# A change to a kernel

A Trainium2 kernel in raw Bass. Each change is traced through the code before it is run; then its result is given, and at the end why.

## The inputs

From the reference program:

~~~python
D_MODEL = 1024
BATCH = 1
SEQ = 256
DEPTH = 2
DEC_BATCH = 8
DEC_SEQ = 1
PAST_LEN = 2048
PAGE_SIZE = 128
HEAD_DIM = 64
MIX_WIDTH = D_MODEL
X_HEADS = 4
X_WIDTH = X_HEADS * HEAD_DIM
TOK_WIDTH = MIX_WIDTH - X_WIDTH
N_MEM = 256
M_HEADS = 8
M_HEAD_DIM = TOK_WIDTH // M_HEADS
CONV_W = 4
MLSTM_CHUNK = 64
N_Q = TOK_WIDTH // HEAD_DIM
N_KV = 4
GROUP = N_Q // N_KV
KV_WIDTH = N_KV * HEAD_DIM
CMP_STRIDE = 16
CMP_LEN = 2 * CMP_STRIDE
SLC_BLOCK = 64
N_SEL = 16
WINDOW = 512
Q_BLOCK = 128
D_FF = 2816
N_EXPERTS = 8
TOP_K = 2
E_FF = 7 * D_MODEL // 4
N_A = (DEPTH + 1) // 2
N_B = DEPTH // 2
A_IN = 4 * TOK_WIDTH + 2 * M_HEADS + X_WIDTH
B_IN = TOK_WIDTH + 6 * KV_WIDTH + 3 * N_Q + X_WIDTH
RMS_EPS = 1e-6
NEG = -1e30
BIG = 1e9
kernel_name = 'hybrid_mlstm_nsa_memory_decoder_step'
~~~

The reference program's inputs, by name, type and shape:

~~~text
x_prompt: float32 [1, 256, 1024]
x_sample: float32 [8, 1, 1024]
cache_mem_k: float32 [2, 8, 256, 4, 64]
cache_mem_v: float32 [2, 8, 256, 4, 64]
state_mlstm_C: float32 [1, 8, 8, 96, 96]
state_mlstm_n: float32 [1, 8, 8, 96]
state_mlstm_m: float32 [1, 8, 8]
state_mlstm_conv: float32 [1, 8, 3, 1536]
cache_nsa: float32 [1, 160, 128, 4, 4, 64]
cache_nsa_win: float32 [1, 8, 512, 2, 4, 64]
page_table: int32 [8, 16]
mem_prompt: float32 [1, 256, 1024]
norm_mix: float32 [2, 1024]
norm_mem: float32 [2, 1024]
norm_ffn: float32 [2, 1024]
norm_final: float32 [1024]
w_mem_kv: float32 [2, 1024, 512]
w_in_a: float32 [1, 1024, 3344]
b_gate_a: float32 [1, 16]
conv_a: float32 [1, 4, 1536]
head_norm_a: float32 [1, 768]
w_in_b: float32 [1, 1024, 2596]
b_gate_b: float32 [1, 36]
w_cmp1: float32 [1, 2, 2048, 64]
w_cmp2: float32 [1, 2, 64, 64]
pe_cmp: float32 [1, 2, 32, 64]
w_out: float32 [2, 1024, 1024]
w_ffn_gu: float32 [1, 1024, 5632]
w_ffn_d: float32 [1, 2816, 1024]
w_router: float32 [1, 1024, 8]
w_moe_gu: float32 [1, 8, 1024, 3584]
w_moe_d: float32 [1, 8, 1792, 1024]
~~~

## The kernel

This version passes the check below. Parts that the changes do not touch are left out, as marked.

~~~python
from contextlib import ExitStack
import numpy as np
import concourse.bass as bass
from concourse import mybir
F32 = mybir.dt.float32
F32R = mybir.dt.float32r
I32 = mybir.dt.int32
ALU = mybir.AluOpType
ACT = mybir.ActivationFunctionType
AX = mybir.AxisListType
P = 128
D = 1024
KT = D // P
TP, TS = 256, 8
NT = TP + TS
HD = 64
MH, MD = 8, 96
TOK = MH * MD
NQ, NKV, GRP = 12, 4, 3
NMEM = 256
XH = 4
# ... lines 22 to 26 left out
CST = 16
NSEG = PAST // CST
NCMP = NSEG - 1
NBLK = PAST // 64
NSEL = 16
EPS = 1e-6
FAR = 1e30
SLOPES = [float(np.float32(2.0) ** np.float32(-8.0 * (h + 1) / NQ)) for h in range(NQ)]
RING = 3
# ... lines 36 to 44 stand in the diff
    "proj_ev": (("woa_ev", 8), ("bq_ev", 6), ("bkv_ev", 9), ("wob_ev", 8)),
    "turn_ev": (("set_ev", 17), ("cvo_ev", 4), ("kd_ev", 8), ("kn_ev", 2), ("om_ev", 6), ("ur_lo", 6)),
    "once_dve": tuple((n, 1) for n in (
        "pre0", "mt_s", "bd0", "qk_done", "n_s", "bd", "hsq", "ms_q0", "ms_d0", "ms_p0", "ms_pte0", "mixm0", "u_split0",
        "bg_ev", "ms_q1", "ms_d1", "ms_p1", "ms_pte1", "mixm1", "qr_ev", "pc_d0", "pc_w", "pc_oe", "q12", "pc_d",
# ... lines 50 to 56 left out
    "once_act": (("ms_e0", 1), ("gates", 3), ("ms_e1", 1), ("pc_e0", 1), ("pc_te", 1), ("pc_e", 1),
# ... lines 58 to 67 left out
GUC, GUJ, GUK = 448, 4, 2
# ... lines 69 to 121 left out
def _cmp_prompt_arrays():
# ... lines 123 to 125 left out
    bias = -np.where(d >= 0, d, FAR) * np.array(SLOPES)[:, None]
# ... lines 127 to 132 left out
def bc(ap, axis, n):
    v = ap.unsqueeze(axis)
    shape = list(v.shape)
    shape[axis] = n
    return v.broadcast_to(tuple(shape))
def chunk_list(I):
# ... lines 139 to 143 left out
    def std(name, read, w, c0, c1, kt=KT):
        add(name, read, (0, P, (kt, c1 - c0), kview(w, c0, c1)))
    wa, wb, wo, wm = I["w_in_a"][0], I["w_in_b"][0], I["w_out"], I["w_mem_kv"]
    std("mkv0", ("mkv_mm", 2), wm[0], 0, 512)
    std("gxa", ("g_mm", 3), wa, 3072, 3344)
    for c in range(8):
        read = (("qk_mm", 4 * c + 4), ("v_mm", 3 * (c - 4) + 3), ("o_mm", 4 * (c - 6) + 4))[(c >= 4) + (c >= 6)]
        std(("q", "k", "v", "o")[c // 2] + str(c % 2), read, wa, 384 * c, 384 * c + 384)
    for m in range(4):
        sl = slice(256 * m, 256 * m + 256)
# ... lines 154 to 156 left out
    for j in range(DFF // 256):
        gu = I["w_ffn_gu"][0]
        add(f"gu{j}", ("ff_mm", 2 * j + 2), (0, P, (KT, 256), kview(gu, 256 * j, 256 * j + 256)),
            (KT * 256, P, (KT, 256), kview(gu, DFF + 256 * j, DFF + 256 * j + 256)))
# ... lines 161 to 171 stand in the diff
class Ring:
    def __init__(self, ch):
        self.at, loads = {}, [0] * RING
        for n, (name, _, dmas) in enumerate(ch):
# ... lines 176 to 178 left out
def build(nc, I, O):
    ctx = ExitStack()
    with ctx:
# ... lines 182 to 189 left out
        def S(name):
            name = STAGE.get(name, (name,))[0]
            if name not in sems:
                sems[name] = ctx.enter_context(nc.semaphore(name))
            return sems[name]
        def done(name, n=1):
            sem, before = STAGE.get(name, (name, 0))
            return S(sem), before + n
        bank = [ctx.enter_context(nc.psum_tensor(f"bank{i}", [P, 512], F32)) for i in range(8)]
# ... lines 199 to 216 left out
        uT, uT_r = sb_split("uT", [P, KT, NT])
# ... lines 218 to 222 left out
        mkv = sb("mkv", [P, 2, 512])
        mkT = sb("mkT", [P, 2, NMEM])
        xq = sb("xq", [P, 2, NT])
        mixm = sb("mixm", [P, 2, NT])
        small = sb("small", [P, 512])
# ... lines 228 to 230 left out
        def area(*shape, base=arena):
            n = int(np.prod(shape[1:]))
            a = top[0]
            top[0] += n
            assert top[0] <= nfree, (top[0], nfree)
            v = base[0:shape[0], a:a + n]
            if len(shape) > 2:
                names = "abcd"[:len(shape) - 1]
                v = v.rearrange(f"p ({' '.join(names)}) -> p {' '.join(names)}",
                                **{x: s for x, s in zip(names[:-1], shape[1:-1])})
            return v
# ... lines 242 to 250 left out
        sq = area(P, KT, NT)
# ... lines 252 to 380 left out
        kvS = area(TS, 6, 256)
# ... lines 382 to 388 left out
        perow = area(32, P)
        w2 = area(HD, 2, HD)
        vcp = area(P, NKV, HD)
        kcp2 = area(P, NKV, 16)
        hconst = area(HD, 2)
        pec = area(P, 2, CST)
# ... lines 395 to 397 left out
        qT = area(P, 6, NT)
        w1 = area(P, 2, 8, 2, HD)
        b_work = place()
        mem_u_b = area(P, KT, NMEM)
        top[0] = b_work
        pm_b = area(P, 2, NMEM)
        pmT_b = area(P, 2, 2, P)
# ... lines 405 to 413 stand in the diff
        sc = area(P, 3, 2, TP)
        pT = area(P, 2, 4, P)
        cmpt = area(P, 2, 2, NQ, 16)
        assert place() <= slc0 + CST * 512
        top[0] = slc0 + CST * 512
        x_place = place()
        xts = (ring[:, 1, SLOT // 2:SLOT], uT.rearrange("p k n -> p (k n)")[:, 0:SLOT // 2], area(P, SLOT // 2))
        xt0 = xts[2][:, 0:1024].rearrange("p (k n) -> p k n", k=2)
        hb = area(HD, 2, 512)
        hs = area(P, 2, 512)
        hs, kc = hs[0:HD], hs[HD:P]
# ... lines 425 to 450 left out
        kvP = area(P, 2, 6, 256)
# ... lines 452 to 491 left out
            def link(ins, name=None, signal=True):
                if not signal:
                    return
                s = name or own
                counts[s] = counts.get(s, 0) + 1
                ins.then_inc(S(s), 1)
                eng.wait_ge(*done(s, counts[s]))
# ... lines 499 to 507 left out
        MEMPLACES = [(pm_a, pmT_a, mks_a, mvs_a, mksT_a, xqz_a, pms_a, pmsT_a),
# ... lines 509 to 516 left out
        def gate_up(mm, signal, j, low):
            c0 = (j % 2) * P
# ... lines 519 to 537 left out
        def mem_turn(pe, tr, L):
            pe.wait_ge(S("mkv_ev"), 3 * L + 2)
            for j in range(2):
                for i in range(2):
                    m = tr(bank[5][:, NMEM * j + P * i:NMEM * j + P * i + P], mkv[:, i, P * j:P * j + P], P)
            m.then_inc(S(f"mkT_mm{L}"), 1)
# ... lines 544 to 548 left out
                link(V.tensor_copy(mkv[:, i, :], bank[5 + i][:, :]), "mkv_ev")
        def mem_turn_dve(dve, link, V, L):
            dve.wait_ge(*done(f"mkT_mm{L}"))
            link(V.tensor_copy(mkT.rearrange("p j n -> p (j n)"), bank[5][:, :]), "mkv_ev")
        def mem_store(pool, store, L):
            pool.wait_ge(S("mkv_ev"), 3 * L + 2)
# ... lines 555 to 558 left out
        def mem_load(pool, load, L):
# ... lines 560 to 562 left out
            mks, mvs = MEMPLACES[L][2:4]
            load("ld_mks", mks, I["cache_mem_k"][L].rearrange("b (p r) h d -> p b r (h d)", r=2))
            load("ld_mvs", mvs, I["cache_mem_v"][L].rearrange("b (p r) h d -> p b r (h d)", r=2))
        def mem_attend(pe, mm, tr, L, between=None):
            pm, pmT, mks, mvs, mksT, xqz, pms, pmsT = MEMPLACES[L]
            o = 8 * L
            def scores(n):
                h, i = n // 2, n % 2
                r = slice(64 * (h % 2), 64 * (h % 2) + 64)
                if n >= 2:
                    pe.wait_ge(S("ma_e"), o + n - 1)
                mm(bank[n % 2][:, 0:NMEM], xq[r, h // 2, P * i:P * i + P], mkT[r, h // 2, :]).then_inc(S("ma_s"), 1)
            def turn(n):
                pe.wait_ge(S("ma_p"), o + n + 1)
                if n >= 2:
                    pe.wait_ge(S("ma_pt"), o + n - 1)
                for t in range(2):
                    m = tr(bank[2 + n % 2][:, P * t:P * t + P], pm[:, n % 2, P * t:P * t + P], P)
                m.then_inc(S("ma_t"), 1)
            def values(n):
                h = n // 2
                pe.wait_ge(S("ma_pt"), o + n + 1)
                if n >= 2:
                    pe.wait_ge(S("ma_oe"), o + n - 1)
                for t in range(2):
                    m = mm(bank[4 + n % 2][:, 0:P], mkv[:, t, 256 + P * (h // 2):256 + P * (h // 2) + P],
                           pmT[:, n % 2, t, :], t == 0, t == 1)
                m.then_inc(S("ma_o"), 1)
# ... lines 591 to 599 left out
            pe.wait_ge(S("ld_mks"), 16 * L + 16)
            pe.wait_ge(*done(f"ms_q{L}"))
            pe.wait_ge(S("ma_oe"), o + 8)
            def turn_keys(b):
                if b >= 2:
                    pe.wait_ge(S("ms_k"), o + b - 1)
                for j in range(2):
                    for r in range(2):
                        m = tr(bank[b % 2][:, 256 * j + P * r:256 * j + P * r + P], mks[:, b, r, P * j:P * j + P], P)
                m.then_inc(S("ms_t"), 1)
            turn_keys(0)
            for b in range(TS):
                if b + 1 < TS:
                    turn_keys(b + 1)
                pe.wait_ge(S("ms_k"), o + b + 1)
# ... lines 615 to 617 left out
                m.then_inc(S("ms_s"), 1)
# ... lines 619 to 621 left out
            pe.wait_ge(S("ms_k"), o + 8)
# ... lines 623 to 626 left out
            pe.wait_ge(S("ld_mvs"), 16 * L + 16)
# ... lines 628 to 634 left out
        def mem_attend_dve(dve, link, V, L):
            pm, pmT, mks, mvs, mksT, xqz, pms, pmsT = MEMPLACES[L]
            o = 8 * L
            st = small[:, 0:64]
# ... lines 639 to 642 left out
            def maximum(n):
                dve.wait_ge(S("ma_s"), o + n + 1)
                link(V.tensor_reduce(st[:, 4 * (n % 2):4 * (n % 2) + 1], bank[n % 2][:, 0:NMEM], AX.X, ALU.max, negate=True), "ma_mx")
            def out(n):
                h, i = n // 2, n % 2
                r = slice(64 * (h % 2), 64 * (h % 2) + 64)
                dve.wait_ge(S("ma_o"), o + n + 1)
                link(V.tensor_copy(mixm[r, h // 2, P * i:P * i + P], bank[4 + n % 2][r, 0:P]), "ma_oe")
            maximum(0)
            maximum(1)
            for n in range(8):
                dve.wait_ge(S("ma_e"), o + n + 1)
                link(V.reciprocal(st[:, 4 * (n % 2) + 2:4 * (n % 2) + 3], st[:, 4 * (n % 2) + 1:4 * (n % 2) + 2]))
                link(V.tensor_scalar(pm[:, n % 2, :], pm[:, n % 2, :], st[:, 4 * (n % 2) + 2:4 * (n % 2) + 3], None, ALU.mult), "ma_p")
                dve.wait_ge(S("ma_t"), o + n + 1)
                link(V.tensor_copy(pmT[:, n % 2, :, :].rearrange("p t n -> p (t n)"), bank[2 + n % 2][:, 0:256]), "ma_pt")
# ... lines 659 to 663 left out
            for i in range(4):
                dve.wait_ge(S("ms_s"), o + 2 * i + 2)
                link(V.tensor_copy(pms[:, 2 * i:2 * i + 2, :].rearrange("p b n -> p (b n)"), bank[4 + i][0:XH, :]))
            mx, sm = small[0:XH, 64:72], small[0:XH, 72:80]
# ... lines 668 to 676 left out
            ov = bank[1][:, 0:32].rearrange("p (b c) -> p b c", b=TS)
            for h in range(XH):
                r = slice(64 * (h % 2), 64 * (h % 2) + 64)
                link(V.tensor_copy(mixm[r, h // 2, TP:NT], ov[r, :, 2 * (h // 2) + h % 2]), f"mixm{L}" if h == XH - 1 else None)
        def mem_attend_act(act, link, f, L):
            pm, pmT, mks, mvs, mksT, xqz, pms, pmsT = MEMPLACES[L]
            o = 8 * L
            st = small[:, 0:64]
            for n in range(8):
                act.wait_ge(S("ma_mx"), o + n + 1)
                if n >= 2:
                    act.wait_ge(S("ma_t"), o + n - 1)
                link(f(pm[:, n % 2, :], bank[n % 2][:, 0:NMEM], ACT.Exp, bias=st[:, 4 * (n % 2):4 * (n % 2) + 1],
                       accum_out=st[:, 4 * (n % 2) + 1:4 * (n % 2) + 2]), "ma_e")
            for b in range(TS):
                act.wait_ge(S("ms_t"), o + b + 1)
                if b >= 2:
                    act.wait_ge(S("ms_s"), o + b - 1)
# ... lines 695 to 700 stand in the diff
            mem_project(mm, w, 1, 0)
# ... lines 702 to 729 stand in the diff
            for k in range(KT):
                mm(bank[2][0:TS, 64:100], uT[:, k, TP:NT], w[:, k, 0:36], k == 0, k == KT - 1)
            for c in range(3):
# ... lines 733 to 744 stand in the diff
                    pe.wait_ge(*done("kd_ev", n - 1))
# ... lines 746 to 762 stand in the diff
            compress_prompt_pe(pe, mm, tr)
            pe.wait_ge(*done("qr_ev"))
            compress_keys(pe, mm, 0)
            compress_values(pe, mm, 0)
            pe.wait_ge(*done("kd_ev", 8))
            pe.wait_ge(S("kve"), 1)
            for i in range(2):
                for h in range(NQ):
                    r, a = slice(64 * (h % 2), 64 * (h % 2) + 64), 16 * (NQ * i + h)
                    m = mm(bank[5 + h % 2][:, a:a + 15], qT[r, h // 2, P * i:P * i + P], kcp2[r, h // GRP, 0:15])
# ... lines 773 to 778 left out
            for r in range(GRP):
                for a in range(8):
                    m = mm(bank[5 + r][:, HD * a:HD * a + HD], pcT3[32 * r:32 * r + 15, a, :], vcp[32 * r:32 * r + 15, a % 4, :])
            m.then_inc(S("pc_o"), 1)
            pe.wait_ge(*done("pc_oe"))
            def scores(n):
                h, i = n // 2, n % 2
                g, nk, r = h // GRP, P * (i + 1), slice(64 * (h % 2), 64 * (h % 2) + 64)
                q = qT[r, h // 2, P * i:P * i + P]
                if n:
                    pe.wait_ge(S("ps"), n)
                if n >= 2:
                    pe.wait_ge(S("p_oe"), n - 1)
                mm(bank[5][:, 0:nk], q, kdup[r, 0, g, 0:nk])
                mm(bank[5][:, TP:TP + nk], q, kdup[r, 1, g, 0:nk]).then_inc(S("p_s"), 1)
# ... lines 794 to 802 left out
            def values(n):
                h, i = n // 2, n % 2
                g = h // GRP
                pe.wait_ge(S("p_te"), n + 1)
                if n + 1 < 2 * NQ:
                    pe.wait_ge(S("ps"), n + 2)
                for br in range(2):
                    for t in range(i + 1):
                        m = mm(bank[5][:, HD * br:HD * br + HD], pT[:, n % 2, 2 * br + t, :],
                               kvP[:, t, 3 + 2 * br, HD * g:HD * g + HD], t == 0, t == i)
                m.then_inc(S("p_o"), 1)
# ... lines 814 to 824 left out
            for j in range(6):
# ... lines 826 to 829 left out
                m.then_inc(S("om_mm"), 1)
# ... lines 831 to 840 left out
            m.then_inc(S("pct"), 1)
# ... lines 842 to 847 left out
            def turn(n):
                b, c, j, keys = key_rows(n)
                if n % 10 == 0:
                    pe.wait_ge(S(f"ld_g{b % 3}"), 256 * (b // 3 + 1))
                if n % 10 == 8:
                    pe.wait_ge(S(f"ld_win{b % 2}"), 16 * (b // 2 + 1))
                if n >= 2:
                    pe.wait_ge(S("kt_e"), n - 1)
                for r in range(4):
                    m = tr(bank[n % 2][:, P * r:P * r + P], keys[:, r, :], P)
                m.then_inc(S("kt_t"), 1)
            def scores_s(b):
# ... lines 860 to 931 left out
            for m_ in range(KT):
# ... lines 933 to 936 left out
                c0 = (m_ % 2) * P
# ... lines 938 to 940 left out
                m.then_inc(S("wob_mm"), 1)
# ... lines 942 to 949 left out
            for n in range(6):
# ... lines 951 to 954 left out
                m.then_inc(S("ur_mm"), 1)
# ... lines 956 to 1040 left out
            for i in range(3):
# ... lines 1042 to 1044 left out
                m.then_inc(S("xr_mm"), 1)
# ... lines 1046 to 1055 left out
        def piece(t, o, r):
            q, j = t // 2 % 2, t % 2
            src = bank[t % 2][HD * o:HD * o + HD, :].rearrange("p (n i r) -> p r i n", i=8, r=2)[:, r, :, :]
            dst = flat(t)[HD * r:HD * r + HD, :].rearrange("p (i g n) -> p i g n", i=8, g=NKV)
            return dst[:, :, 2 * j + o, 32 * q:32 * q + 32], src
        def piece0(n, o, r):
            kd, j = n // 2, n % 2
            src = bank[n % 2][HD * o:HD * o + HD, 0:TP].rearrange("p (n i r) -> p r i n", i=8, r=2)[:, r, :, :]
            dst = xt0[HD * r:HD * r + HD, kd, :].rearrange("p (i g n) -> p i g n", i=8, g=NKV)
# ... lines 1065 to 1082 left out
        def compress_pe(pe, mm, tr, beside):
            def turn(t):
                c, h, kd = phase(t)
                q, j = t // 2 % 2, t % 2
                if t % 8 == 0:
                    pe.wait_ge(S(f"ld_c{h}"), 128 * c)
                for part in range(2):
                    pe.wait_ge(S(f"xe{part}"), 4 + t - 1)
                for n in range(4):
                    a = 256 * kd + P * j
                    m = tr(bank[t % 2][:, P * n:P * n + P], gat[:, h, 4 * q + n, a:a + P], P)
                m.then_inc(S("ct"), 1)
# ... lines 1095 to 1122 left out
        def compress_keys(pe, mm, c):
# ... lines 1124 to 1129 left out
            mm(bank[7][0:HD, 0:NKV * nv], w2[:, 0, :], hs[:, 0, 0:NKV * nv]).then_inc(S("kv2"), 1)
# ... lines 1131 to 1219 left out
        def compress_act(act, link, f, beside):
            for t in range(STEPS):
# ... lines 1222 to 1224 left out
                for r in range(2):
                    link(f(*piece(t, 0, r), ACT.Copy), "xe0", r == 1)
# ... lines 1227 to 1231 left out
                beside(t)
            compress_second(act, link, f, TS, 0)
            compress_second(act, link, f, TS, 1)
        def compress_gelu(act, link, f, c):
            nv = (TP // CST if c == 0 else NSEG) - 1
            for kd in range(2):
                act.wait_ge(S("hs"), 2 * c + kd + 1)
                o = hs[:, kd, 0:NKV * nv]
                link(f(o, o, ACT.Gelu_apprx_tanh, bias=hconst[:, kd:kd + 1]), "ge" if kd else None)
        def layer_b_dve(dve, link, V, norm):
            dve.wait_ge(S("ma_o"), 8)
# ... lines 1243 to 1276 stand in the diff
            q4 = qrow.rearrange("p (g r d) -> p g r d", g=NKV, r=GRP)
            for br in range(2):
                link(V.tensor_tensor(qprod.rearrange("p (g r d) -> p g r d", g=NKV, r=GRP), q4,
                                     bc(kvS[:, 2 + 2 * br, :].rearrange("p (g d) -> p g d", g=NKV), 2, GRP), ALU.mult))
                link(V.tensor_reduce(new_s[:, br, :], qprod.rearrange("p (h d) -> p h d", h=NQ), AX.X, ALU.add, negate=True))
# ... lines 1282 to 1291 left out
            bias, seen = cmpt[:, 0, :, :, 0:15], cmpt[:, 1, :, :, 0:15]
            mp, lp = (small[:, a:a + 24].rearrange("p (i h) -> p i h", i=2) for a in (192, 216))
            for o in range(2):
                src = bank[5 + o][:, 0:384].rearrange("p (i h n) -> p i h n", i=2, h=NQ)
# ... lines 1296 to 1310 left out
            def spread_queries(h):
                g = h // GRP
                src = qT[64 * (h % 2):64 * (h % 2) + 64, h // 2, TP:NT]
                link(V.tensor_copy(q12[:, :, g, h], src))
                link(V.tensor_copy(qblk[64 * (g % 2):64 * (g % 2) + 64, :, g // 2, h], src), "q12" if h == NQ - 1 else None)
# ... lines 1316 to 1324 left out
            def weigh(n):
                h, i = n // 2, n % 2
                s2 = small[:, 128 + 8 * (n % 4) + 2:128 + 8 * (n % 4) + 4]
                dve.wait_ge(S("p_e"), n + 1)
                link(V.reciprocal(s2, s2))
                link(V.tensor_tensor(s2, s2, gp[:, i, NQ + h:36:NQ], ALU.mult))
            def out(n):
                h, i = n // 2, n % 2
                b0 = 128 + 8 * (n % 4)
                o = oP[:, i, HD * h:HD * h + HD]
                dve.wait_ge(S("p_o"), n + 1)
                for br in range(2):
                    link(V.scalar_tensor_tensor(o, bank[5][:, HD * br:HD * br + HD], small[:, b0 + 2 + br:b0 + 3 + br], o,
                                                ALU.mult, ALU.add), "p_oe" if br else None)
# ... lines 1339 to 1351 left out
            for j in range(6):
                dve.wait_ge(*done("om_mm", j + 1))
# ... lines 1354 to 1356 left out
            mx, p_ = small[0:NQ, 160:168], pc[:, :, 0:NCMP]
# ... lines 1358 to 1372 left out
            dve.wait_ge(*done("pct"))
# ... lines 1374 to 1440 left out
            def low_part(c, e):
# ... lines 1442 to 1446 left out
                V.tensor_tensor(unit_low(c), unit_slot(c), unit_high(c), ALU.subtract).then_inc(S("m_sp"), 1)
            for m_ in range(KT):
                dve.wait_ge(*done("wob_mm", m_ + 1))
# ... lines 1450 to 1510 left out
            def low_hidden(e, g):
                first, n = TURNS[g]
                dve.wait_ge(S("m_th"), e * GUJ + (g + 1))
                V.tensor_tensor(hT_e[:, 1, first:first + n, :].rearrange("p k n -> p (k n)"), bank[6 + g % 2][:, 0:P * n],
                                hT_e[:, 0, first:first + n, :].rearrange("p k n -> p (k n)"), ALU.subtract).then_inc(S("m_tl"), 1)
# ... lines 1516 to 1543 left out
            def weigh_y(i):
                rows = P if i < 2 else TS
                dve.wait_ge(*done("xr_mm", i + 1))
# ... lines 1547 to 1552 left out
            def scale_y(i):
# ... lines 1554 to 1557 left out
                link(V.reciprocal(r, r), f"f_rc{i}")
# ... lines 1559 to 1567 left out
            scale_y(2)
        def layer_b_act(act, link, f, root):
            root(3, NT)
            act.wait_ge(*done("bg_ev"))
# ... lines 1572 to 1578 stand in the diff
            link(f(scp[:, :, :, 0:15], scp[:, :, :, 0:15], ACT.Exp), "pc_e0")
            act.wait_ge(*done("pc_t"))
            for i in range(2):
                link(f(pcT3[:, 4 * i:4 * i + 4, :].rearrange("p a q -> p (a q)"), bank[6 + i][0:96, :], ACT.Copy),
                     "pc_te" if i else None)
            def expo(n):
# ... lines 1585 to 1587 left out
                for br in range(2):
                    s_ = sc[:, n % 3, br, 0:nk]
                    link(f(s_, s_, ACT.Exp, bias=small[:, b0 + br:b0 + 1 + br], accum_out=small[:, b0 + 2 + br:b0 + 3 + br]),
                         "p_e" if br else None)
            def turned(n):
                nk = P * (n % 2 + 1)
                act.wait_ge(S("p_t"), n + 1)
                if n >= 2:
                    act.wait_ge(S("p_o"), n - 1)
                link(f(pT[:, n % 2, :, :].rearrange("p (a t) n -> p a (t n)", a=2)[:, :, 0:nk],
                       bank[6][:, :].rearrange("p (a k) -> p a k", a=2)[:, :, 0:nk], ACT.Copy), "p_te")
# ... lines 1599 to 1621 left out
            def high_part(c, e):
# ... lines 1623 to 1625 left out
                f(unit_high(c), unit_slot(c), ACT.Copy).then_inc(S("m_hi"), 1)
# ... lines 1627 to 1631 left out
            for n in range(6):
                i, cols = n // 2, slice(512 * (n % 2), 512 * (n % 2) + 512)
                b_ = bank[(4, 5, 0, 1, 6, 7)[n]]
                act.wait_ge(*done("ur_mm", n + 1))
# ... lines 1636 to 1649 left out
            def high_hidden(e, g):
                first, n = TURNS[g]
                act.wait_ge(S("m_tr"), e * GUJ + (g + 1))
                f(hT_e[:, 0, first:first + n, :].rearrange("p k n -> p (k n)"), bank[6 + g % 2][:, 0:P * n], ACT.Copy).then_inc(S("m_th"), 1)
# ... lines 1654 to 1696 left out
        def layer_b_pool(pool, load, store):
# ... lines 1698 to 1711 left out
            pool.wait_ge(*done("bkv_ev", 9))
# ... lines 1713 to 1721 left out
            pool.wait_ge(*done("mixm1"))
# ... lines 1723 to 1736 left out
            def low_pooled(e):
                for c in POOLED:
                    pool.wait_ge(S("m_hi"), e * UNITS + c + 1)
                    nc.gpsimd.tensor_tensor(unit_low(c), unit_slot(c), unit_high(c), ALU.subtract).then_inc(S("m_sq"), 1)
# ... lines 1741 to 1770 left out
        def moe_load(sp):
            def load(c, e):
                s = c % USLOTS
                if c < 4 * GUJ:
                    half, u, part = c // 8, c // 4 % 2, c % 4
                    a = EFF * u + 2 * GUC * half
                    src = I["w_moe_gu"][0, e].rearrange("(k p) c -> p k c", p=P)[:, GUK * part:GUK * part + GUK, a:a + 2 * GUC]
                else:
                    first, n = DOWN0[c - 4 * GUJ], DOWNK[c - 4 * GUJ]
                    src = I["w_moe_d"][0, e].rearrange("(k p) c -> p k c", p=P)[:, first:first + n, :]
                sp.dma_start(unit_slot(c), src).then_inc(S(f"mw{s}"), 16)
# ... lines 1782 to 1817 left out
        def _(sp):
# ... lines 1819 to 1827 left out
            def load(n):
# ... lines 1829 to 1833 left out
                for off, parts, dims, src in dmas:
                    k = int(np.prod(dims))
                    sp.dma_start(ring[0:parts, s, off:off + k].rearrange("p (k c) -> p k c", k=dims[0]), src)\
                      .then_inc(S(f"w_in{s}"), 16)
            first_late = len(chunks) - 3
            assert first_late % RING == 2
# ... lines 1840 to 1846 stand in the diff
                    if b:
                        sp.wait_ge(S("ct"), 4 + 16 * (b - 1) + 8 * half + 8)
                    for l in range(8):
                        sp.dma_start(gat[:, half, l, :], page_rows(numbers[8 * half + l], 0)).then_inc(S(f"ld_c{half}"), 16)
# ... lines 1851 to 1879 left out
        def _(pe):
            def got(name):
                s, loaded = ring_at.at[name]
                pe.wait_ge(S(f"w_in{s}"), loaded)
                return slot_view(name)
            def mm(out, lhsT, rhs, first=True, last=True, **kw_):
                return nc.tensor.matmul(out, lhsT, rhs, start=first, stop=last, **kw_)
            def tr(out, in_, n):
                return nc.tensor.transpose(out, in_, ident[0:n, 0:n])
# ... lines 1889 to 1923 left out
            pe.wait_ge(S("mkv_ev"), 3)
# ... lines 1925 to 1935 left out
            for t in range(16):
# ... lines 1937 to 1940 left out
                c0 = (t % 4) * MD
# ... lines 1942 to 1955 left out
            for t in range(MH):
# ... lines 1957 to 1962 left out
                c0 = (t % 4) * MD
# ... lines 1964 to 1990 left out
            def scores(h):
                q, k_ = qk[:, h, :], qk[:, MH + h, :]
                if h >= 2:
                    pe.wait_ge(S("hp"), h - 1)
                mm(s_bank[h % 2][:, 0:TP], k_[:, 0:P], q[:, 0:TP])
                mm(s_bank[h % 2][:, TP:384], k_[:, P:TP], q[:, P:TP])
                mm(m_bank[h % 2][:, 0:TP], sel8[0:MH, h, :], ab[:, 5, :])
                mm(m_bank[h % 2][0:MD, TP:2 * TP], sel8[0:MH, h, 0:MD], ab[:, 6, :]).then_inc(S("sc_mm"), 1)
                if h:
                    pe.wait_ge(S("kw_ev"), h)
                tr(bank[5][:, 0:MD], k_[:, 0:P], MD)
                tr(bank[5][:, MD:2 * MD], k_[:, P:TP], MD).then_inc(S("kt_mm"), 1)
# ... lines 2003 to 2055 left out
            def out_first():
                pe.wait_ge(S("ma_pt"), 8)
# ... lines 2058 to 2090 left out
        def _(dve):
# ... lines 2092 to 2192 left out
            def weigh(h):
                dve.wait_ge(S("wd_x"), h + 1)
                if h >= 2:
                    dve.wait_ge(S("nd_mm"), h - 1)
                s_ = sw[:, h % 2, :]
                link(V.tensor_tensor(s_, wdec[:, h % 2, :], s_bank[h % 2][:, 0:384], ALU.mult))
                link(V.tensor_tensor(s_[:, 0:P], s_[:, 0:P], tri, ALU.mult), signal=False)
                link(V.tensor_tensor(s_[:, TP:384], s_[:, TP:384], tri, ALU.mult), "sw")
                dve.wait_ge(S("kt_mm"), h + 1)
                if h >= 2:
                    dve.wait_ge(S("c_mm"), h - 1)
                link(V.tensor_scalar(kw[:, h % 2, 0, :], bank[5][:, 0:MD], bT[:, 0, MH + h:MH + h + 1], None, ALU.mult), signal=False)
                link(V.tensor_scalar(kw[:, h % 2, 1, :], bank[5][:, MD:2 * MD], bT[:, 1, MH + h:MH + h + 1], None, ALU.mult), "kw_ev")
# ... lines 2206 to 2280 left out
            def piece(n):
# ... lines 2282 to 2284 left out
                if n < DFF // P:
                    c0 = (n % 2) * P
# ... lines 2287 to 2308 left out
        def _(act):
            link = chain(act, "act")
            def f(out, in_, fn, **kw_):
                return nc.scalar.activation(out, in_, fn, **kw_)
# ... lines 2313 to 2341 left out
            for n in range(6):
                act.wait_ge(*done("v_mm", n + 1))
                c, i = n // 3, n % 3
                dst = vp[:, i, 384 * c:384 * c + 384] if i < 2 else vs[:, 384 * c:384 * c + 384]
# ... lines 2346 to 2369 left out
        def _(pool):
            def load(name, dst, src, **kw_):
                pool.dma_start(dst, src, **kw_).then_inc(S(name), 16)
            stores, named = [0], {}
            def store(dst, src, name="stored"):
                pool.dma_start(dst, src).then_inc(S(name), 16)
# ... lines 2376 to 2423 left out
def kernel(**inputs):
# ... lines 2425 to 2427 left out
    arrays, I, O = {}, {}, {}
# ... lines 2429 to 2431 left out
    for name, a in laid.items():
        a = np.ascontiguousarray(a)
        arrays[f"in_{name}"] = a
        I[name] = nc.dram_tensor(f"in_{name}", a.shape, mybir.dt.from_np(a.dtype), kind="ExternalInput").ap()
# ... lines 2436 to 2440 left out
~~~

## The check

Each version is built for the chip and then run in the instruction-level simulator with its race detector on. The run must end, and the outputs must be finite and agree with the reference within bounds. A version can fail by a data race, a semaphore race, a deadlock, NaN or inf, wrong values, a read of memory that it has not written, or a refusal by the build. The simulator fills memory that was never written with NaN and refuses most reads of bytes that still belong to an earlier tile. The race detector takes semaphore waits and drains, with what follows from them, as order. Queue order serves between TensorE's matmuls and transposes, except in the row-tile case below; on another engine it does not order a compute instruction's write after an earlier compute instruction's read, whatever the distance. It also counts as data races, when nothing orders them, two engines on one PSUM bank and 32-partition quadrant, reads included; two matmuls from different row tiles of one tiling mode into one bank and quadrant; and two Pool instructions in which different Q7 cores both read or both write the same 16 partitions, the cores being counted from each operand's start partition. A wait on an engine's compute instruction covers its earlier compute instructions. Most reads of SBUF or PSUM bytes last written under another tensor's name are refused, padding included.

## Change 1, to the kernel above

~~~diff
--- before.py
+++ after.py
@@ -36,9 +36,9 @@
 SLOT = 4096
 SHARED = {
     "proj_mm": (("g_mm", 3), ("qk_mm", 16), ("v_mm", 6), ("o_mm", 8), ("woa_mm", 8),
-                ("bq_mm", 6), ("bkv_mm", 9), ("bg_mm", 3), ("wob_mm", 8)),
+                ("bg_mm", 3), ("bq_mm", 6), ("bkv_mm", 9), ("wob_mm", 8)),
     "turn_mm": (("set_mm", 17), ("cvh_mm", 1), ("cvo_mm", 4), ("bT_mm", 1), ("qks_mm", 1), ("ms_pt0", 1),
-                ("kd_mm", 8), ("kn_mm", 2), ("ms_pt1", 1), ("om_mm", 6), ("pct", 1), ("ur_mm", 6), ("xr_mm", 3)),
+                ("ms_pt1", 1), ("kd_mm", 8), ("kn_mm", 2), ("om_mm", 6), ("pct", 1), ("ur_mm", 6), ("xr_mm", 3)),
     "once_mm": (("mkT_mm0", 1), ("gb_mm", 1), ("hn_mm", 1), ("hn_bc", 8), ("ms_o0", 1), ("mkT_mm1", 1), ("ms_o1", 1), ("qr_mm", 1),
                 ("pc_s0", 1), ("pc_t", 1), ("pc_o", 1), ("im", 1), ("oc_mm", 1), ("cm_t", 1), ("cm_b", 1), ("cm_o", 1),
                 ("rt", 1), ("cum", 1)),
@@ -161,11 +161,11 @@
     for m in range(KT):
         std(f"dn{m}", ("ff_mm", DFF // P + m + 1), I["w_ffn_d"][0], P * m, P * m + P, kt=DFF // P)
     std("mkv1", ("mkv_mm", 4), wm[1], 0, 512)
+    std("gxb", ("bg_mm", 3), wb, 2304, 2596)
     for c in range(2):
         std(f"bq{c}", ("bq_mm", 3 * c + 3), wb, 384 * c, 384 * c + 384)
     for c in range(3):
         std(f"bkv{c}", ("bkv_mm", 3 * c + 3), wb, 768 + 512 * c, 1280 + 512 * c)
-    std("gxb", ("bg_mm", 3), wb, 2304, 2596)
     for m in range(4):
         std(f"wob{m}", ("wob_mm", 2 * m + 2), wo[1], 256 * m, 256 * m + 256)
     return ch
@@ -405,9 +405,9 @@
         mks_b = area(P, TS, 2, 256)
         mvs_b = area(P, TS, 2, 256)
         mksT_b = area(P, 2, 512)
-        xqz_b = area(P, TS, 2, XH)
-        pms_b = sq.rearrange("p k n -> p (k n)")[0:XH, 0:TS * NMEM].rearrange("p (b n) -> p b n", b=TS)
-        pmsT_b = area(P, TS, 2, XH)
+        xqz_b = area(P, TS, 2, 32)
+        pms_b = sq.rearrange("p k n -> p (k n)")[:, 0:2 * NMEM].rearrange("p (a n) -> p a n", a=2)
+        pmsT_b = sq.rearrange("p k n -> p (k n)")[:, 512:1024].rearrange("p (a r m) -> p a r m", a=2, r=2)
         mem_end = place()
         top[0] = b_work
         gat = ring[:, 0:RING:2, :].rearrange("p s (l d) -> p s l d", l=8)
@@ -695,6 +695,155 @@
                 link(f(mksT[:, b % 2, :], bank[b % 2][:, :], ACT.Copy), "ms_k")
             act.wait_ge(*done(f"ms_d{L}"))
             link(f(pms, pms, ACT.Exp), f"ms_e{L}")
+        def memory_pe(pe, mm, tr):
+            pm, pmT, mks, mvs, mksT, xqz, pms, pmsT = MEMPLACES[1]
+            o = 8
+            def scores(n):
+                h, i = n // 2, n % 2
+                r = slice(64 * (h % 2), 64 * (h % 2) + 64)
+                if n == 0:
+                    pe.wait_ge(S("mkv_ev"), 6)
+                else:
+                    pe.wait_ge(S("ma_e"), o + n)
+                mm(bank[3][:, 0:NMEM], xq[r, h // 2, P * i:P * i + P], mkT[r, h // 2, :]).then_inc(S("ma_s"), 1)
+            def turn(n):
+                pe.wait_ge(S("ma_p"), o + n + 1)
+                if n:
+                    pe.wait_ge(S("ma_pt"), o + n)
+                for t in range(2):
+                    m = tr(bank[4][:, P * t:P * t + P], pm[:, n % 2, P * t:P * t + P], P)
+                m.then_inc(S("ma_t"), 1)
+            def values(n):
+                h = n // 2
+                pe.wait_ge(S("ma_pt"), o + n + 1)
+                if n:
+                    pe.wait_ge(S("ma_oe"), o + n)
+                for t in range(2):
+                    m = mm(bank[5][:, 0:P], mkv[:, t, 256 + P * (h // 2):256 + P * (h // 2) + P],
+                           pmT[:, n % 2, t, :], t == 0, t == 1)
+                m.then_inc(S("ma_o"), 1)
+            def turn_keys(b):
+                if b == 0:
+                    pe.wait_ge(S("ld_mks"), 32)
+                if b >= 2:
+                    pe.wait_ge(S("ms_k"), o + b - 1)
+                for j in range(2):
+                    for r in range(2):
+                        m = tr(bank[6 + b % 2][:, 256 * j + P * r:256 * j + P * r + P], mks[:, b, r, P * j:P * j + P], P)
+                m.then_inc(S("ms_t"), 1)
+            def scores_s(b):
+                if b == 0:
+                    pe.wait_ge(*done("ms_q1"))
+                pe.wait_ge(S("ms_k"), o + b + 1)
+                for j in range(2):
+                    m = mm(bank[2][32 * (b // 2):32 * (b // 2) + 32, NMEM * (b % 2):NMEM * (b % 2) + NMEM], xqz[:, b, j, :],
+                           mksT[:, b % 2, 256 * j:256 * j + 256], j == 0, j == 1)
+                m.then_inc(S("ms_s"), 1)
+            def slot(t):
+                if 0 <= t - 2 < 8:
+                    turn(t - 2)
+                if t < 8:
+                    scores(t)
+                if 0 <= t - 3 < 8:
+                    values(t - 3)
+                if 0 <= t - 4 < TS:
+                    turn_keys(t - 4)
+                if 0 <= t - 5 < TS:
+                    scores_s(t - 5)
+                if t == 14:
+                    pe.wait_ge(*done("ms_p1"))
+                    for a in range(2):
+                        for r in range(2):
+                            m = tr(bank[3][:, P * (2 * a + r):P * (2 * a + r) + P], pms[:, a, P * r:P * r + P], P)
+                    m.then_inc(S("ms_pt1"), 1)
+            def values_s():
+                pe.wait_ge(S("ld_mvs"), 32)
+                pe.wait_ge(*done("ms_pte1"))
+                pe.wait_ge(S("ma_pt"), o + 8)
+                for b in range(TS):
+                    for j in range(2):
+                        for r in range(2):
+                            a = 32 * (b // 2) + 2 * j
+                            m = mm(bank[4][:, 4 * b + 2 * j:4 * b + 2 * j + 2], mvs[:, b, r, P * j:P * j + P],
+                                   pmsT[:, b % 2, r, a:a + 2], r == 0, r == 1)
+                m.then_inc(S("ms_o1"), 1)
+            return slot, values_s
+        def memory_dve(dve, link, V):
+            pm, pmT, mks, mvs, mksT, xqz, pms, pmsT = MEMPLACES[1]
+            o = 8
+            st = small[:, 0:64]
+            def spread_queries():
+                link(V.memset(xqz, 0.0))
+                for h in range(XH):
+                    r = slice(64 * (h % 2), 64 * (h % 2) + 64)
+                    link(V.tensor_copy(xqz[r, :, h // 2, h], xq[r, h // 2, TP:NT]), "ms_q1" if h == XH - 1 else None)
+            def maximum(n):
+                dve.wait_ge(S("ma_s"), o + n + 1)
+                link(V.tensor_reduce(st[:, 4 * (n % 2):4 * (n % 2) + 1], bank[3][:, 0:NMEM],
+                                     AX.X, ALU.max, negate=True), "ma_mx")
+            def weigh(n):
+                dve.wait_ge(S("ma_e"), o + n + 1)
+                link(V.reciprocal(st[:, 4 * (n % 2) + 2:4 * (n % 2) + 3], st[:, 4 * (n % 2) + 1:4 * (n % 2) + 2]))
+                link(V.tensor_scalar(pm[:, n % 2, :], pm[:, n % 2, :], st[:, 4 * (n % 2) + 2:4 * (n % 2) + 3], None, ALU.mult), "ma_p")
+            def turned(n):
+                dve.wait_ge(S("ma_t"), o + n + 1)
+                link(V.tensor_copy(pmT[:, n % 2, :, :].rearrange("p t n -> p (t n)"), bank[4][:, 0:NMEM]), "ma_pt")
+            def out(n):
+                h, i = n // 2, n % 2
+                r = slice(64 * (h % 2), 64 * (h % 2) + 64)
+                dve.wait_ge(S("ma_o"), o + n + 1)
+                link(V.tensor_copy(mixm[r, h // 2, P * i:P * i + P], bank[5][r, 0:P]), "ma_oe")
+            def slot(t):
+                mx, sm = small[:, 64:66], small[:, 66:68]
+                both = bank[2][:, :].rearrange("p (a n) -> p a n", a=2)
+                if 0 <= t - 1 < 8:
+                    weigh(t - 1)
+                if t < 8:
+                    maximum(t)
+                if 0 <= t - 2 < 8:
+                    turned(t - 2)
+                if 0 <= t - 3 < 8:
+                    out(t - 3)
+                if t == 12:
+                    dve.wait_ge(S("ms_s"), o + TS)
+                    link(V.tensor_reduce(mx, both, AX.X, ALU.max))
+                    link(V.tensor_tensor(pms, both, bc(mx, 2, NMEM), ALU.subtract), "ms_d1")
+                if t == 13:
+                    dve.wait_ge(*done("ms_e1"))
+                    link(V.tensor_reduce(sm, pms, AX.X, ALU.add))
+                    link(V.reciprocal(sm, sm))
+                    link(V.tensor_tensor(pms, pms, bc(sm, 2, NMEM), ALU.mult), "ms_p1")
+                if t == 14:
+                    dve.wait_ge(*done("ms_pt1"))
+                    link(V.tensor_copy(pmsT.rearrange("p a r m -> p (a r m)"), bank[3][:, :]), "ms_pte1")
+            def out_s():
+                dve.wait_ge(*done("ms_o1"))
+                ov = bank[4][:, 0:32].rearrange("p (b c) -> p b c", b=TS)
+                for h in range(XH):
+                    r = slice(64 * (h % 2), 64 * (h % 2) + 64)
+                    link(V.tensor_copy(mixm[r, h // 2, TP:NT], ov[r, :, 2 * (h // 2) + h % 2]), "mixm1" if h == XH - 1 else None)
+            return spread_queries, slot, out_s
+        def memory_act(act, link, f):
+            pm, pmT, mks, mvs, mksT, xqz, pms, pmsT = MEMPLACES[1]
+            o = 8
+            st = small[:, 0:64]
+            for t in range(15):
+                if t < 8:
+                    act.wait_ge(S("ma_mx"), o + t + 1)
+                    if t >= 2:
+                        act.wait_ge(S("ma_t"), o + t - 1)
+                    a = 4 * (t % 2)
+                    link(f(pm[:, t % 2, :], bank[3][:, 0:NMEM], ACT.Exp, bias=st[:, a:a + 1],
+                           accum_out=st[:, a + 1:a + 2]), "ma_e")
+                b = t - 4
+                if 0 <= b < TS:
+                    act.wait_ge(S("ms_t"), o + b + 1)
+                    if b >= 2:
+                        act.wait_ge(S("ms_s"), o + b - 1)
+                    link(f(mksT[:, b % 2, :], bank[6 + b % 2][:, :], ACT.Copy), "ms_k")
+                if t == 13:
+                    act.wait_ge(*done("ms_d1"))
+                    link(f(pms, pms, ACT.Exp), "ms_e1")
         def layer_b_pe(pe, mm, tr, got, norm):
             pe.wait_ge(S("mem_u"), 2)
             w = got("mkv1")
@@ -702,28 +851,7 @@
             norm(3, NT)
             mem_project(mm, w, 1, 1)
             pe.wait_ge(S("nrm_out"), 4)
-            for t in range(6):
-                if t % 3 == 0:
-                    w = got(f"bq{t // 3}")
-                if t >= 2:
-                    pe.wait_ge(*done("bq_ev", t - 1))
-                c0 = (t % 3) * P
-                for k in range(KT):
-                    m = mm(bank[t % 2][:, 0:NT], w[:, k, c0:c0 + P], uT[:, k, :], k == 0, k == KT - 1)
-                m.then_inc(S("bq_mm"), 1)
-            mem_turn(pe, tr, 1)
-            for n in range(9):
-                c, i = n // 3, n % 3
-                if i == 0:
-                    w = got(f"bkv{c}")
-                if n >= 3:
-                    pe.wait_ge(*done("bkv_ev", n - 2))
-                a, z = P * i, min(P * i + P, NT)
-                for k in range(KT):
-                    m = mm(bank[2 + i][0:z - a, :], uT[:, k, a:z], w[:, k, :], k == 0, k == KT - 1)
-                m.then_inc(S("bkv_mm"), 1)
             w = got("gxb")
-            pe.wait_ge(*done("bkv_ev", 9))
             for i in range(2):
                 for k in range(KT):
                     mm(bank[2 + i][:, 0:36], uT[:, k, P * i:P * i + P], w[:, k, 0:36], k == 0, k == KT - 1)
@@ -733,12 +861,30 @@
                 for k in range(KT):
                     m = mm(bank[4][0:NQ, TS * c:TS * c + TS], w[:, k, NQ * c:NQ * c + NQ], uT[:, k, TP:NT], k == 0, k == KT - 1)
             m.then_inc(S("bg_mm"), 1)
-            pe.wait_ge(S("mkv_ev"), 6)
+            pe.wait_ge(S("mkv_ev"), 5)
             for j in range(2):
                 for k in range(KT):
-                    m = mm(bank[5 + j][:, 0:NT], w[:, k, 36 + P * j:36 + P * j + P], uT[:, k, :], k == 0, k == KT - 1)
+                    m = mm(bank[6 + j][:, 0:NT], w[:, k, 36 + P * j:36 + P * j + P], uT[:, k, :], k == 0, k == KT - 1)
                 m.then_inc(S("bg_mm"), 1)
-            pe.wait_ge(*done("bq_ev", 6))
+            mem_turn(pe, tr, 1)
+            beside, values_b = memory_pe(pe, mm, tr)
+            for t in range(15):
+                if t in (0, 3):
+                    w = got(f"bq{t // 3}")
+                if t >= 6 and t % 3 == 0:
+                    w = got(f"bkv{t // 3 - 2}")
+                if t >= 2:
+                    pe.wait_ge(*(done("bq_ev", t - 1) if t < 8 else done("bkv_ev", t - 7)))
+                c0, i = (t % 3) * P, t % 3
+                a, z = P * i, min(P * i + P, NT)
+                for k in range(KT):
+                    if t < 6:
+                        m = mm(bank[t % 2][:, 0:NT], w[:, k, c0:c0 + P], uT[:, k, :], k == 0, k == KT - 1)
+                    else:
+                        m = mm(bank[t % 2][0:z - a, :], uT[:, k, a:z], w[:, k, :], k == 0, k == KT - 1)
+                m.then_inc(S("bq_mm" if t < 6 else "bkv_mm"), 1)
+                beside(t)
+            pe.wait_ge(*done("bkv_ev", 9))
             for n in range(8):
                 br, g = n // 4, n % 4
                 if n >= 2:
@@ -746,17 +892,16 @@
                 for t in range(2):
                     m = tr(bank[n % 2][0:HD, P * t:P * t + P], kvP[:, t, 2 + 2 * br, HD * g:HD * g + HD], P)
                 m.then_inc(S("kd_mm"), 1)
-            pe.wait_ge(*done("bg_ev"))
             pe.wait_ge(S("ld_w1"), 96)
-            tr(bank[3][:, 0:32], perow, 32).then_inc(S("kn_mm"), 1)
+            tr(bank[6][:, 0:32], perow, 32).then_inc(S("kn_mm"), 1)
+            values_b()
             pe.wait_ge(*done("kn_ev", 1))
             for c in range(2):
                 for i in range(CST):
-                    m = mm(bank[4][0:HD, c:c + 1], w1[:, c, i % 8, i // 8, :], pec[:, c, i:i + 1], i == 0, i == CST - 1)
+                    m = mm(bank[7][0:HD, c:c + 1], w1[:, c, i % 8, i // 8, :], pec[:, c, i:i + 1], i == 0, i == CST - 1)
             m.then_inc(S("kn_mm"), 1)
             pe.wait_ge(*done("kn_ev", 2))
-            mem_attend(pe, mm, tr, 1)
-            pe.wait_ge(*done("mixm1"))
+            pe.wait_ge(*done("kd_ev", 8))
             for t in range(6):
                 m = tr(bank[6 + t // 4][0:TS, P * (t % 4):P * (t % 4) + P], qT[:, t, TP:NT], P)
             m.then_inc(S("qr_mm"), 1)
@@ -1243,34 +1388,38 @@
             link(V.tensor_tensor(mem_u_b, memT[:, :, :], bc(gain[:, MEM1 * KT:MEM1 * KT + KT], 2, NMEM), ALU.mult), "mem_u")
             norm(3, xT[:, :, :], NT, uT[:, :, :], MIX1)
             mem_rows_dve(dve, link, V, 1)
-            for t in range(6):
-                dve.wait_ge(*done("bq_mm", t + 1))
-                link(V.tensor_scalar(qT[:, t, :], bank[t % 2][:, 0:NT], HD ** -0.5, None, ALU.mult), "bq_ev")
-            mem_turn_dve(dve, link, V, 1)
-            for n in range(9):
-                c, i = n // 3, n % 3
-                dve.wait_ge(*done("bkv_mm", n + 1))
-                dst = kvP[:, i, 2 * c:2 * c + 2, :] if i < 2 else kvS[:, 2 * c:2 * c + 2, :]
-                src = bank[2 + i][0:(P if i < 2 else TS), :].rearrange("p (a d) -> p a d", a=2)
-                link(V.tensor_copy(dst, src), "bkv_ev")
             dve.wait_ge(*done("bg_mm", 1))
             dve.wait_ge(S("ld_gbb"), 32)
             for i in range(2):
                 link(V.tensor_tensor(gp[:, i, :], bank[2 + i][:, 0:36], gbp, ALU.add))
             link(V.tensor_tensor(g8, bank[2][0:TS, 64:100], gbp[0:TS, :], ALU.add))
             link(V.tensor_tensor(g12, bank[4][0:NQ, 0:3 * TS].rearrange("p (c b) -> p c b", c=3), bc(gb12, 2, TS), ALU.add), "bg_ev")
-            dve.wait_ge(*done("bg_mm", 3))
-            link(V.tensor_scalar(xq[:, 0, :], bank[5][:, 0:NT], HD ** -0.5, None, ALU.mult))
-            link(V.tensor_scalar(xq[:, 1, :], bank[6][:, 0:NT], HD ** -0.5, None, ALU.mult))
+            for j in range(2):
+                dve.wait_ge(*done("bg_mm", j + 2))
+                link(V.tensor_scalar(xq[:, j, :], bank[6 + j][:, 0:NT], HD ** -0.5, None, ALU.mult))
+            mem_turn_dve(dve, link, V, 1)
+            spread_memory, beside, out_b = memory_dve(dve, link, V)
+            spread_memory()
+            for t in range(15):
+                if t < 6:
+                    dve.wait_ge(*done("bq_mm", t + 1))
+                    link(V.tensor_scalar(qT[:, t, :], bank[t % 2][:, 0:NT], HD ** -0.5, None, ALU.mult), "bq_ev")
+                else:
+                    c, i = t // 3 - 2, t % 3
+                    dve.wait_ge(*done("bkv_mm", t - 5))
+                    dst = kvP[:, i, 2 * c:2 * c + 2, :] if i < 2 else kvS[:, 2 * c:2 * c + 2, :]
+                    src = bank[t % 2][0:(P if i < 2 else TS), :].rearrange("p (a d) -> p a d", a=2)
+                    link(V.tensor_copy(dst, src), "bkv_ev")
+                beside(t)
             for n in range(8):
                 dve.wait_ge(*done("kd_mm", n + 1))
                 link(V.tensor_copy(kdup[0:HD, n // 4, n % 4, :], bank[n % 2][0:HD, 0:TP]), signal=False)
                 link(V.tensor_copy(kdup[HD:P, n // 4, n % 4, :], bank[n % 2][0:HD, 0:TP]), "kd_ev")
             dve.wait_ge(*done("kn_mm", 1))
-            link(V.tensor_copy(pec.rearrange("p a b -> p (a b)"), bank[3][:, 0:32]), "kn_ev")
+            link(V.tensor_copy(pec.rearrange("p a b -> p (a b)"), bank[6][:, 0:32]), "kn_ev")
+            out_b()
             dve.wait_ge(*done("kn_mm", 2))
-            link(V.tensor_copy(hconst, bank[4][0:HD, 0:2]), "kn_ev")
-            mem_attend_dve(dve, link, V, 1)
+            link(V.tensor_copy(hconst, bank[7][0:HD, 0:2]), "kn_ev")
             dve.wait_ge(*done("qr_mm"))
             link(V.tensor_copy(qrow[:, 0:512], bank[6][0:TS, :]))
             link(V.tensor_copy(qrow[:, 512:TOK], bank[7][0:TS, 0:TOK - 512]), "qr_ev")
@@ -1572,7 +1721,7 @@
             link(f(gp, gp, ACT.Sigmoid), "gates")
             link(f(g12, g12, ACT.Sigmoid), "gates")
             link(f(g8, g8, ACT.Sigmoid), "gates")
-            mem_attend_act(act, link, f, 1)
+            memory_act(act, link, f)
             compress_prompt_act(act, link, f)
             compress_gelu(act, link, f, 0)
             act.wait_ge(*done("pc_d0"))
@@ -1840,7 +1989,7 @@
             for n in range(first_late):
                 load(n)
             sp.wait_ge(S("ld_pt"), 16)
-            sp.wait_ge(*done("bg_mm", 3))
+            sp.wait_ge(*done("bkv_mm", 9))
             for b in range(TS):
                 numbers = page_numbers(b)
                 for half in range(2):
~~~

### Trace

1. Hunks in order.
- SHARED: `bg_mm` moves before `bq_mm` in `proj_mm`, and `ms_pt1` before `kd_mm` in `turn_mm`.
- chunk_list: `gxb` is loaded before `bq0`.
- Areas: `xqz_b` grows to [P,8,2,32]. `pms_b` becomes sq columns 0:512 and `pmsT_b` sq columns 512:1024, both on 128 partitions.
- New `memory_pe`, `memory_dve` and `memory_act` use banks 2 to 7 and the ma_*/ms_* semaphores.
- layer_b_pe: the gates come first on banks 2, 3, 4, xq on banks 6 and 7, mkT on bank 5. A 15-trip loop puts projections in banks 0/1. kd stays in 0/1, perow goes to 6, hconst to 7.
- DVE and ACT follow, and SP waits for `bkv_mm` 9 instead of `bg_mm` 3.

2. Do the shared counts still follow the issue order?
- PE increments bg 3, bq 6, bkv 9, then wob, as `proj_mm` lists. `ms_pt1` comes at t=14, before kd 8 and kn 2, as `turn_mm` lists.
- `once_mm` has mkT_mm1, ms_o1, qr_mm. PE issues mem_turn, values_b, qr: the same order.
- `once_dve` has bg_ev, ms_q1, ms_d1, ms_p1, ms_pte1, mixm1, qr_ev. DVE emits bg_ev, spread, slots 12, 13, 14, out_b, qr: the same.
- `once_act` has gates 3, ms_e1, pc_e0, and ACT keeps that order. `proj_ev` and `turn_ev` keep bq, bkv and kd, kn. Counts agree.

3. Is the ring consistent? The chunk count is unchanged, so `first_late % RING == 2` holds. wob0 is index first_late-1, slot 1, which makes bkv2 slot 0, bkv1 slot 2 and bkv0 slot 1. `gat` is `ring[:, 0:RING:2, :]`, slots 0 and 2. Its page loads now wait `done("bkv_mm", 9)`, the last read of both slots. The old `bg_mm` wait would no longer have covered them, and it was replaced.

4. Gates and xq. Banks 2 to 4 are written after `nrm_out` 4. Which bank norm uses is in left-out lines. Its scaled output depends on its reduction, so the fourth output follows those reads. Banks 6/7 for xq wait `mkv_ev` 5, which covers both `bank[5 + i]` evacuations. mem_turn on bank 5 has the same wait. DVE takes bg_mm 1, 2, 3 in turn, then `mkv_ev` 6. That value therefore covers every gate read of banks 2, 3, 4, both xq reads and mkT.

5. Projection loop.
- t=0,1 write banks 0,1 without a wait, as the old bq trips did.
- t=2 waits bq_ev 1 (trip 0). t=6 waits bq_ev 5 (trip 4, bank 0) and t=7 waits bq_ev 6. t=8 waits bkv_ev 1 (trip 6). t=14 waits bkv_ev 7 (trip 12). Each is the previous user of its bank.
- Slices: t=6..14 give i=0,1,2 with rows 128, 128, 8. The DVE destination uses c=t//3-2 = 0,0,0,1,.. and matches `got`.

6. Can the three engines lock?
- t=0: scores(0) needs mkv_ev 6, given before the DVE loop. maximum(0) needs ma_s 9, exp(0) needs ma_mx 9.
- t=1: scores(1) waits ma_e 9. DVE weigh(0) waits ma_e 9, then maximum(1) waits ma_s 10.
- t=2: turn(0) waits ma_p 9. scores(2) waits ma_e 10, from ACT t=1. ACT t=2 waits ma_mx 11 and ma_t 9. DVE turned(0) waits ma_t 9.
- t=3: turn(1) needs ma_p 10 and ma_pt 9, from earlier DVE slots. values(0) needs ma_pt 9.
- t=7: values(4) needs ma_pt 13 (DVE slot 6) and ma_oe 12 (slot 6). turn_keys(3) needs ms_k 10 (ACT t=5). scores_s(2) needs ms_k 11 (ACT t=6, whose ms_s wait is 9, from PE slot 5).
- t=12: scores_s(7) needs ms_k 16 (ACT t=11). DVE slot 12 waits ms_s 16. ACT t=13 waits ms_d1, DVE slot 13 waits ms_e1, and PE slot 14 waits ms_p1.
- Every wait looks back to an earlier slot, or to an earlier op in the same one. No cycle appears.

7. Buffer reuse in those slots.
- bank 3: scores(n) waits ma_e for n-1, which also covers the maximum.
- pm: exp(t) waits the transpose of t-2. st bias: maximum(t) follows weigh(t-1), hence exp(t-2).
- pmT: turned(n) follows out(n-2) in the previous slot, so values(n-2) is complete.
- bank 4: turn(n) waits ma_pt for n-1. bank 5: values(n) waits ma_oe for n-1.
- mksT: ACT waits ms_s of b-2. Banks 6/7: turn_keys(b) waits ms_k of b-2.
- bank 3 again at t=14: exp(7) read it, and turn(7) waited ma_p 16, which follows ma_e 16. This closes too.
- The K=64 row tiles of scores alternate between 0 and 64 in bank 3. The ma_e wait separates them, so they cannot overlap.

8. Sample scores. `bank[2][32 * (b // 2):..., 256 * (b % 2)...]` with a 32-column weight: start partitions 0, 32, 64, 96 are legal column tiles, with K=128. For b=1, j=0 sets `start` and clears the bits of bank 2, quadrant 0. The Trainium skill's PSUM page says only bits are cleared, so b=0's finished data stays. All four quadrants and 512 columns are written, rows 4 to 31 being zero from the memset xqz. The softmax of a zero row is finite. Reductions [128,2,256] to [128,2] fit; the subtraction has one PSUM input.

9. Sample values. Score column is P*r+p for key 2p+r. Transposing `pms[:, a, P*r:...]` gives pmsT[p, a, r, m] with m=32*(b//2)+h. The slice starts at 32*(b//2)+2j, two heads. b=7, j=1: m=98,99 with a=1, output columns 30,31. out_s reads column 4b+h for head h, on half h%2. Indexing is right. Bank 4 is free by ma_pt 16, and ms_pte1 covers pmsT.

10. Space and overlays. sq has 8*264=2112 columns, so 1024 fit. norm(3) is its previous user and finished before uT was used. Earlier `pms_b` claimed columns 0:2048 on four rows in the same stage; whether anything sits in other rows is not printed. mem_end grows by 384 words; the total cannot be formed. pm_b overlays mem_u_b, but exp follows mkv_ev 6, after the last mem_project.

11. Tail. kd waits bkv_ev 9 for banks 0/1. perow to bank 6: ms_k 16 was already waited. hconst to bank 7: likewise. DVE takes kn_mm 1, emits kn_ev 1, then out_b waits ms_o1, which PE issues before waiting kn_ev 1. The dropped `mixm1` wait: DVE emits kn_ev 2 after out_b, and PE waits kn_ev 2, so mixm and the memory areas are finished before the xt0 overlay is filled. The new kd_ev 8 wait frees banks 0/1 for compress_prompt.

12. Pool. PE now needs `ld_mks` 32 at t=4, and DVE needs `ld_gbb` 32 before bq_ev 1. Pool waits `bkv_ev` 9 in its own stream. If either load stood behind that wait, the run would lock. The lines before it (1698 to 1711) and mem_load's own waits are left out, so this stays open. Room for both loads exists there.

13. No fault follows from the printed lines. The riskiest new access is out_b's and the memory areas' release without `mixm1`, closed by `pe.wait_ge(*done("kn_ev", 2))`. The main residue is the unseen Pool order, a possible deadlock. The forecast is a pass.

Verdict before the run: it passes the check (chance of passing: 80 in 100).

### Result

The version passed the check.

## Why change 1 passed

A near version failed with a data race:

~~~text
PsumBankConflict: PSUM bank conflict (core 0): DVE READ(bank3) and the earlier PE WRITE(bank3) both use PSUM bank 3, partitions 0-31, and nothing orders them: the earlier instruction is PE instruction #2507 and engine DVE is only synchronized with PE instructions through #2498.
Prior Instruction I-6091 :  PE Matmult out=[dt.float32@bank3_set+256:[[512, 128], [1, 256]]] in=[dt.float32@mkT_set:[[512, 64], [1, 256]], dt.float32@xq_set+128:[[528, 64], [1, 128]]] start_tensor_calc=True stop_tensor_calc=True tile_size=(64, 128) tile_position=(0, 0)  update:S[ma_s]++1
[cut]
~~~

From that version to this one (the hunks that bear on the fault; one other is left out):

~~~diff
--- before.py
+++ after.py
@@ -704,22 +704,21 @@
                 if n == 0:
                     pe.wait_ge(S("mkv_ev"), 6)
-                if n >= 2:
-                    pe.wait_ge(S("ma_e"), o + n - 1)
-                mm(bank[3][:, NMEM * i:NMEM * i + NMEM], xq[r, h // 2, P * i:P * i + P], mkT[r, h // 2, :]).then_inc(S("ma_s"), 1)
+                else:
+                    pe.wait_ge(S("ma_e"), o + n)
+                mm(bank[3][:, 0:NMEM], xq[r, h // 2, P * i:P * i + P], mkT[r, h // 2, :]).then_inc(S("ma_s"), 1)
             def turn(n):
                 pe.wait_ge(S("ma_p"), o + n + 1)
-                if n >= 2:
-                    pe.wait_ge(S("ma_pt"), o + n - 1)
+                if n:
+                    pe.wait_ge(S("ma_pt"), o + n)
                 for t in range(2):
-                    a = NMEM * (n % 2) + P * t
-                    m = tr(bank[4][:, a:a + P], pm[:, n % 2, P * t:P * t + P], P)
+                    m = tr(bank[4][:, P * t:P * t + P], pm[:, n % 2, P * t:P * t + P], P)
                 m.then_inc(S("ma_t"), 1)
             def values(n):
                 h = n // 2
                 pe.wait_ge(S("ma_pt"), o + n + 1)
-                if n >= 2:
-                    pe.wait_ge(S("ma_oe"), o + n - 1)
+                if n:
+                    pe.wait_ge(S("ma_oe"), o + n)
                 for t in range(2):
-                    m = mm(bank[5][:, P * (n % 2):P * (n % 2) + P], mkv[:, t, 256 + P * (h // 2):256 + P * (h // 2) + P],
+                    m = mm(bank[5][:, 0:P], mkv[:, t, 256 + P * (h // 2):256 + P * (h // 2) + P],
                            pmT[:, n % 2, t, :], t == 0, t == 1)
                 m.then_inc(S("ma_o"), 1)
@@ -781,5 +780,5 @@
             def maximum(n):
                 dve.wait_ge(S("ma_s"), o + n + 1)
-                link(V.tensor_reduce(st[:, 4 * (n % 2):4 * (n % 2) + 1], bank[3][:, NMEM * (n % 2):NMEM * (n % 2) + NMEM],
+                link(V.tensor_reduce(st[:, 4 * (n % 2):4 * (n % 2) + 1], bank[3][:, 0:NMEM],
                                      AX.X, ALU.max, negate=True), "ma_mx")
             def weigh(n):
@@ -835,5 +834,5 @@
                         act.wait_ge(S("ma_t"), o + t - 1)
                     a = 4 * (t % 2)
-                    link(f(pm[:, t % 2, :], bank[3][:, NMEM * (t % 2):NMEM * (t % 2) + NMEM], ACT.Exp, bias=st[:, a:a + 1],
+                    link(f(pm[:, t % 2, :], bank[3][:, 0:NMEM], ACT.Exp, bias=st[:, a:a + 1],
                            accum_out=st[:, a + 1:a + 2]), "ma_e")
                 b = t - 4
~~~

The easiest place to break is the single score bank shared by three engines. PE writes scores(n) into `bank[3][:, 0:NMEM]`, DVE reads it in `maximum(n)`, and ACT reads it in `Exp`. `pe.wait_ge(S("ma_e"), o + n)` keeps scores(n) behind exp(n-1). That exp waited `ma_mx`, so both readers are finished.

The near version put odd n at column 256 of the same bank and waited only `if n >= 2`, one trip further back. Different columns do not help: the rule, from the check's text and the PSUM page, goes by bank and 32-partition quadrant. The message shows it. The PE write `bank3_set+256` with `xq_set+128` at `tile_position=(0, 0)` is scores(1), which had no `ma_e` wait. The DVE read is `maximum(0)`, which waits only `ma_s` 9 from scores(0): the gap from #2498 to #2507 is the eight `bq` matmuls of t=1 and scores(1) itself. Scores(1) now waits `ma_e` 9.

The same tightening is made for banks 4 and 5: `turn(n)` waits `ma_pt` o + n, and `values(n)` waits `ma_oe` o + n.

On a chip. No chip run of this version is shown, and a pass in the simulator leaves that open.

The trace in hindsight. The forecast was right. Step 7 decided it: "scores(n) waits `ma_e` for n-1, which also covers the maximum", with the matching waits for banks 4 and 5. Recounted: o = 8, so scores(1) waits 9 and scores(2) waits 10, turn(1) waits `ma_pt` 9, values(4) waits `ma_oe` 12, and the area grows by 384 words. Step 13 ranked the dropped `mixm1` wait as the riskiest place, while the near run failed at bank 3, which step 7 had closed. Step 12 rested on left-out Pool lines and "Room for both loads exists there" was a guess; the pass settles that doubt about a lock, as well as the fit and the sq overlay left open in step 10.

To carry over. When pipelined scores, transposes or values are moved into one PSUM bank that other engines read, check that each PE write waits for the last reader of the previous trip, since separate column halves of a bank give no protection.
